# A change to a kernel

A Trainium2 kernel in Tile. Each change is traced through the code before it is run; then its result is given, and at the end why.

## The inputs

From the reference program:

~~~python
D_MODEL = 1024
BATCH = 1
SEQ = 512
DEPTH = 1
FOX_HEADS = 8
FOX_HEAD_DIM = 64
FOX_WIDTH = FOX_HEADS * FOX_HEAD_DIM
Q_BLOCK = 128
SSD_HEADS = 8
SSD_HEAD_DIM = 64
SSD_WIDTH = SSD_HEADS * SSD_HEAD_DIM
SSD_GROUPS = 2
SSD_STATE = 64
SSD_CONV = 4
SSD_CHUNK = 128
SSD_CONV_DIM = SSD_WIDTH + 2 * SSD_GROUPS * SSD_STATE
S5_GROUP = 16
S5_WIDTH = 512
S5_GROUPS = S5_WIDTH // S5_GROUP
S5_STATE = 64
D_FF = 2816
FFN_CONV = 3
N_BRANCH = 3
BRANCH_WIDTH = 512
ALPHA = (2 * DEPTH) ** 0.25
BETA = (8 * DEPTH) ** -0.25
LN_EPS = 1e-5
RMS_EPS = 1e-5
D_IN_PROJ = 3 * FOX_WIDTH + FOX_HEADS + SSD_WIDTH + SSD_CONV_DIM + SSD_HEADS + S5_WIDTH + N_BRANCH * D_MODEL
kernel_name = "fox_ssd_s5_gated_hybrid_deepnorm"
_first_inputs = setup_inputs
_narrow_inputs = setup_inputs
~~~

The reference program's inputs, by name, type and shape:

~~~text
x: float32 [1, 512, 1024]
w_in: float32 [1, 1024, 6416]
fox_f_bias: float32 [1, 8]
ssd_conv_w: float32 [1, 4, 768]
ssd_conv_b: float32 [1, 768]
ssd_dt_bias: float32 [1, 8]
ssd_a_log: float32 [1, 8]
ssd_d: float32 [1, 8]
ssd_norm_w: float32 [1, 512]
s5_a_re: float32 [1, 32, 64]
s5_a_im: float32 [1, 32, 64]
s5_b_re: float32 [1, 32, 64, 16]
s5_b_im: float32 [1, 32, 64, 16]
s5_c_re: float32 [1, 32, 16, 64]
s5_c_im: float32 [1, 32, 16, 64]
s5_log_step: float32 [1, 32]
s5_d: float32 [1, 512]
s5_w_glu: float32 [1, 512, 512]
s5_b_glu: float32 [1, 512]
w_branch: float32 [1, 3, 512, 1024]
b_gate: float32 [1, 3, 1024]
w_out: float32 [1, 1024, 1024]
ln1_g: float32 [1, 1024]
ln1_b: float32 [1, 1024]
ffn_w_up: float32 [1, 1024, 5632]
ffn_conv_w: float32 [1, 3, 5632]
ffn_conv_b: float32 [1, 5632]
ffn_w_down: float32 [1, 2816, 1024]
ln2_g: float32 [1, 1024]
ln2_b: float32 [1, 1024]
~~~

## The kernel

This version passes the check below. Parts that the changes do not touch are left out, as marked.

~~~python
from contextlib import ExitStack
import numpy as np
import concourse.bass as bass
import concourse.tile as tile
from concourse import mybir
from concourse._compat import with_exitstack
F32 = mybir.dt.float32
F32R = mybir.dt.float32r
I32 = mybir.dt.int32
AF = mybir.ActivationFunctionType
ALU = mybir.AluOpType
AX = mybir.AxisListType
P = 128
L = 512
D = 1024
KT = D // P
NB = L // P
H = 8
DFF = 2816
NF = DFF // P
ALPHA = 2.0 ** 0.25
EPS = 1e-5
BIG = 1e30
# ... lines 24 to 37 left out
for _n, _w in [("b_gate", 24), ("ssd_w", 24), ("ssd_b", 6), ("norm_w", 4), ("b_glu", 4),
               ("ln1_g", 8), ("ln1_b", 8), ("ffn_w", 132), ("ffn_b", 44),
               ("a_re", 16), ("a_im", 16), ("log_step", 16), ("a_log", 8), ("ssd_d", 8)]:
# ... lines 41 to 62 stand in the diff
        self.prefetch(self.used + 1 + self.ahead)
        self.used += 1
        return self.out[self.used - 1]
@with_exitstack
def hybrid_trunk_kernel(ctx: ExitStack, tc: tile.TileContext, a, out, taps=None):
    nc = tc.nc
    pe, dve, act, pool, sp = nc.tensor, nc.vector, nc.scalar, nc.gpsimd, nc.sync
    def tap(name, ap):
        if taps is not None and name in taps:
            sp.dma_start(out=taps[name], in_=ap)
    const = ctx.enter_context(tc.tile_pool(name="const", bufs=1))
    rawp = ctx.enter_context(tc.tile_pool(name="rawp", bufs=2))
    ringp = ctx.enter_context(tc.tile_pool(name="ringp", bufs=4))
# ... lines 76 to 81 stand in the diff
    def ps(shape=(P, 512)):
        return psp.tile(list(shape), F32, name="ps", tag="ps")
    def s2(shape, dt=F32, name="s2"):
# ... lines 85 to 90 stand in the diff
        return tiny.tile(list(shape), F32, name=name, tag=name, bufs=bufs)
    def tt(o, x, y, op, eng=None):
        (eng or dve).tensor_tensor(out=o, in0=x, in1=y, op=op)
    def ts(o, x, s1, op0, s2_=None, op1=None, eng=None):
        if op1 is None:
            (eng or dve).tensor_scalar(out=o, in0=x, scalar1=s1, scalar2=None, op0=op0)
        else:
            (eng or dve).tensor_scalar(out=o, in0=x, scalar1=s1, scalar2=s2_, op0=op0, op1=op1)
    def stt(o, x, s, y, op0, op1):
        dve.scalar_tensor_tensor(out=o, in0=x, scalar=s, in1=y, op0=op0, op1=op1)
    def split(hi, lo, x, scale=None):
        if scale is None:
            act.activation(hi, x, AF.Copy)
            tt(lo, x, hi.bitcast(F32), ALU.subtract)
        else:
            act.activation(hi, x, AF.Copy, scale=scale)
            stt(lo, x, scale, hi.bitcast(F32), ALU.mult, ALU.subtract)
    def mm3(o, w, x, first, last):
        pe.matmul(o, w[0], x[0], start=first, stop=False)
        pe.matmul(o, w[0], x[1], start=False, stop=False)
        pe.matmul(o, w[1], x[0], start=False, stop=last)
    def col(n, i, j=None):
        c0 = COLS[n][0]
        return cols[:, c0 + i:c0 + (i + 1 if j is None else j)]
    def last1(x):
        return x.rearrange("p (a o) -> p a o", o=1)
    plan = [(("u", j), a["w_u"][j]) for j in range(4)]
    plan += [(("xbc", j), a["w_xbc"][j]) for j in range(6)]
    plan += [(("z", j), a["w_z"][j]) for j in range(4)]
    plan += [(("v", j), a["w_v"][j]) for j in range(4)]
    for j in range(4):
        plan += [(("q", j), a["w_q"][j]), (("k", j), a["w_k"][j])]
    GLU_AT = 8
    gates = [(r, j) for j in range(KT) for r in range(3)]
    for n, (r, j) in enumerate(gates):
        if n == GLU_AT:
# ... lines 127 to 142 stand in the diff
    xraw = {}
    def load_x(k):
        xraw[k] = s2([P, L], name="xraw")
        sp.dma_start(out=xraw[k], in_=a["xT"][k])
    load_x(0)
    split(fd[0], fd[1], fdw)
    W.prefetch(1)
    split(xp[0][0], xp[0][1], xraw[0])
    load_x(1)
    split(xp[1][0], xp[1][1], xraw[1])
    load_x(2)
    W.prefetch(2)
# ... lines 155 to 157 left out
    ident = small([P, P], "ident")
    tri = small([P, P], "tri")
    def gemm_T(wid, consume):
        wh, wl = W.get(*wid)
        o = acc()
# ... lines 163 to 183 stand in the diff
        yield
    def fill_first():
        fps = ps([16, L])
        o = [acc() for _ in range(4)]
        for i in range(4):
            wh, wl = W.get("u", i)
            for kk in range(2):
                k = 2 * i + kk
                if k + 2 < KT:
                    split(xp[k + 2][0], xp[k + 2][1], xraw[k + 2])
                if k + 4 < KT:
                    load_x(k + 4)
                if k == 2:
                    sp.dma_start(out=fdc, in_=a["fd_cols"])
                    sp.dma_start(out=cols, in_=a["cols"])
                    sp.dma_start(out=ident, in_=a["ident"])
                mm3(fps, (fd[0][:, k, :], fd[1][:, k, :]), xp[k], k == 0, k == KT - 1)
# ... lines 201 to 207 stand in the diff
        V["fd_y"] = y
# ... lines 209 to 214 stand in the diff
    spl, cumt = small([P, 4, 16], "spl"), small([P, 4, 16], "cumt")
    drc = tc.dram_tile([16, L], F32, name="drc")
    hw = small([P, 30], "hw")
    hbg, hb_gate = small([P, 4], "hbg"), small([P, 24], "hb_gate")
    def fd_task():
        fd_y = V.pop("fd_y")
        y_ps = ps([P, 4, 16])
        for b in range(NB):
            pe.transpose(y_ps[:, b, :], fd_y[:, b * P:(b + 1) * P], ident[0:16, 0:16])
        S64 = [P, 64]
        yk = tmp(S64, "fdyk", 1)
        dve.tensor_copy(yk, y_ps.rearrange("p a b -> p (a b)"))
        e_, s_, s2_, p_ = (tmp(S64, "fd" + c_, 1) for c_ in "espq")
        stt(e_, yk, -1.0, yk, ALU.mult, ALU.max)
        act.activation(e_, e_, AF.Exp, scale=-1.0)
        wd = small([P, 16], "wd")
# ... lines 231 to 237 stand in the diff
        tt(s2_, s_, s_, ALU.mult)
        ts(p_, s2_, LOG1P[7], ALU.mult)
        for c_ in (6, 5, 4, 3, 2, 1):
            stt(p_, p_, LOG1P[c_], s2_, ALU.add, ALU.mult)
        stt(p_, p_, LOG1P[0], s_, ALU.add, ALU.mult)
# ... lines 243 to 249 stand in the diff
        ones = small([16, P], "ones")
        dve.memset(ones, 1.0)
        cum = s2([16, L], name="cum")
        init = None
        for b in range(NB):
            s = slice(b * P, (b + 1) * P)
            if b:
                init = tmp([16, 1], "cini", 4)
# ... lines 258 to 264 stand in the diff
            pe.transpose(ct_ps[:, b, :], cum[:, b * P:(b + 1) * P], ident[0:16, 0:16])
        dve.tensor_copy(cumt, ct_ps)
# ... lines 267 to 273 stand in the diff
        k, r, p, keep = (tmp(S16, "ex" + c_, 1) for c_ in "krpm")
        ki = tiny.tile(S16, I32, name="exi", tag="exi", bufs=1)
        ts(keep, x, EXP_LO, ALU.is_ge)
        ts(r, x, EXP_LO, ALU.max, EXP_HI, ALU.min)
        ts(k, r, LOG2E, ALU.mult, MAGIC, ALU.add)
        ts(k, k, MAGIC, ALU.subtract)
        stt(r, k, -LN2_HI, r, ALU.mult, ALU.add)
        stt(r, k, -LN2_LO, r, ALU.mult, ALU.add)
        ts(p, r, EXP_C[7], ALU.mult)
        for j in (6, 5, 4, 3, 2, 1):
            stt(p, p, EXP_C[j], r, ALU.add, ALU.mult)
        ts(p, p, 1.0, ALU.add)
        ts(k, k, 127.0, ALU.add, 8388608.0, ALU.mult)
        dve.tensor_copy(ki, k)
        tt(p, p, keep, ALU.mult)
# ... lines 289 to 300 left out
    def s5_const():
# ... lines 302 to 313 left out
        are, aim = col("a_re", 0, 16), col("a_im", 0, 16)
        ts(q_["lre"], are, -1e-4, ALU.min)
        exp_acc(q_["st"], col("log_step", 0, 16))
        tt(q_["x"], q_["lre"], q_["st"], ALU.mult)
        tt(q_["th"], aim, q_["st"], ALU.mult)
        ts(q_["k"], q_["th"], INV_TWO_PI, ALU.mult, MAGIC, ALU.add)
        ts(q_["k"], q_["k"], MAGIC, ALU.subtract)
        for c_ in (TWO_PI_HI, TWO_PI_MID, TWO_PI_LO):
            stt(q_["th"], q_["k"], -c_, q_["th"], ALU.mult, ALU.add)
        ts(q_["th"], q_["th"], PI_SAFE, ALU.min, -PI_SAFE, ALU.max)
        act.activation(q_["sn"], q_["th"], AF.Sin)
        act.activation(q_["hs"], q_["th"], AF.Sin, scale=0.5)
# ... lines 326 to 328 left out
        tt(q_["rho"], q_["rho"], q_["rho"], ALU.mult)
        tt(q_["cs"], q_["hs"], q_["hs"], ALU.mult)
# ... lines 331 to 337 stand in the diff
        tt(q_["den"], q_["den"], q_["x"], ALU.add)
        dve.reciprocal(q_["r2"], q_["den"])
# ... lines 340 to 345 left out
        tt(q_["x"], q_["x"], q_["y"], ALU.subtract)
# ... lines 347 to 359 left out
        t1, t2, t3, t4 = (s2([P, 16, 16]) for _ in range(4))
        tt(t1, bpr[:, 0], krb, ALU.mult)
        tt(t2, bpr[:, 1], kib, ALU.mult)
        tt(bb[:, 0], t1, t2, ALU.subtract)
        tt(t3, bpr[:, 1], krb, ALU.mult)
        tt(t4, bpr[:, 0], kib, ALU.mult)
        tt(bb[:, 1], t3, t4, ALU.add)
# ... lines 367 to 373 stand in the diff
        for _ in range(3):
            vr, vi = tmp(S16, "s5ur", 3), tmp(S16, "s5ui", 3)
# ... lines 376 to 383 left out
        while n < 64:
            for v_ in range(2):
# ... lines 386 to 394 left out
                tt(er[:, :, n:2 * n], e4[0][:, 0], e4[0][:, 1], ALU.subtract, pool)
                tt(ei[:, :, n:2 * n], e4[1][:, 0], e4[1][:, 1], ALU.add, pool)
            n *= 2
            if n < 64:
                vr, vi = tmp(S16, "s5ur", 3), tmp(S16, "s5ui", 3)
# ... lines 400 to 406 stand in the diff
        pr = slice(4 * qt, 4 * qt + 4)
        SH = [P, 4, 8, 16]
# ... lines 409 to 412 left out
        im_ = [s2(SH, name="s5I") for _ in range(2)]
# ... lines 414 to 416 left out
        tt(im_[0], t1, t2, ALU.subtract)
        t1, t2 = s2(SH), s2(SH)
# ... lines 419 to 425 stand in the diff
                r = slice(64 * hf, 64 * hf + 64)
                pj = 4 * qt + j
# ... lines 428 to 431 left out
        for hf in range(2):
            act.copy(gsb[:, :, hf, :], g_ps[hf])
        tt(gsb[96:128], gsb[96:128], dsk[96:128, qt].rearrange("p (a b c) -> p a b c", a=4, b=2), ALU.add)
        sp.dma_start(out=drg[0:128, P * qt:P * qt + P], in_=gsb.rearrange("p a b c -> p (a b c)"))
        it = []
        for v_ in range(2):
            tp = ps([P, 4, P])
            for jj in range(2):
                for ri in range(2):
                    pe.transpose(tp[:, 2 * jj + ri, :], im_[ri][:, 2 * v_ + jj].rearrange("p s h -> p (s h)"), ident)
# ... lines 442 to 448 stand in the diff
            sp.dma_start(out=mt, in_=bass.AP(drg.tensor, drg.offset + P * qt + 64 * v_,
                                             [[4 * P, P], [16 * 4 * P, 8], [1, 64]]))
            mts.append(mt)
        om = [s2(SH, name="s5O") for _ in range(2)]
# ... lines 453 to 455 left out
        tt(om[0], t1, t2, ALU.add, pool)
        t1, t2 = s2(SH), s2(SH)
# ... lines 458 to 470 stand in the diff
        dru = tc.dram_tile([P, 512], F32, name="dru%d" % qt)
        sp.dma_start(out=dru, in_=up.rearrange("p s c -> p (s c)"))
        s5u[qt] = dru
    def u_load(qt):
        uu = s2([P, 8, 64], name="s5U")
        src = s5u[qt].rearrange("(g h) (s c) -> s h g c", h=16, c=64)
        for s_ in range(8):
            sp.dma_start(out=uu[16 * s_:16 * s_ + 16], in_=src[s_])
# ... lines 479 to 485 stand in the diff
        Er, Ei = SC["E"][qt // 2]
        v = ps([P, 2, 4, 64])
        for j in range(4):
            for hf in range(2):
                r = slice(64 * hf, 64 * hf + 64)
# ... lines 491 to 501 left out
        tt(wv[:, 1], tb[:, 0], tb[:, 1], ALU.subtract)
        sc = s2([P, 2, 256], name="s5S")
        rh = SC["rho"][qt // 2][:, pr].rearrange("p a c -> p (a c)")
# ... lines 505 to 511 stand in the diff
        sr, si = sv[:, 0, :, 0:63], sv[:, 1, :, 0:63]
        er, ei = Er[:, pr, 0:63], Ei[:, pr, 0:63]
        ta, tb = s2([P, 2, 4, 63]), s2([P, 2, 4, 63])
        tt(ta[:, 0], sr, er, ALU.mult)
        tt(ta[:, 1], si, ei, ALU.mult)
        tt(xx[:, 0, :, 1:64], ta[:, 0], ta[:, 1], ALU.subtract)
# ... lines 518 to 524 stand in the diff
                g = 2 * j + hf
                r = slice(64 * hf, 64 * hf + 64)
                pe.matmul(y[hf][:, j, :], mm_[g], uu[:, g, :], start=True, stop=False)
                for ri in range(2):
                    pe.matmul(y[hf][:, j, :], om[ri][r, j].rearrange("p t h -> p (t h)"), xx[r, ri, j, :],
                              start=False, stop=(ri == 1))
# ... lines 531 to 557 stand in the diff
        for jj in range(2):
            j = 2 * i + jj
            o = acc()
            for k in range(4):
                s = slice((4 * jj + k) * P, (4 * jj + k + 1) * P)
                mm3(o, (wh[:, s], wl[:, s]), s5y[k][1], k == 0, k == 3)
            th = s2([P, L], name="gth")
            act.activation(th, o, AF.Tanh, scale=0.25, bias=hbg[:, j:j + 1])
            r = s2([P, L], name="yc")
            stt(r, th, 1.0, s5y[j][0], ALU.add, ALU.mult)
            rv = r.rearrange("p (s c) -> p c s", c=64)
            ycT.append(pair("yc"))
            hv, lv = (x_.rearrange("p (c s) -> p c s", s=8) for x_ in ycT[j])
# ... lines 571 to 576 stand in the diff
            c_ = s2([P, L], name="cv")
            act.activation(c_, o, AF.Identity, scale=hw[:, 4 * j + 3:4 * j + 4], bias=hw[:, 24 + j:25 + j])
            for d_ in (1, 2, 3):
                stt(c_[:, d_:], o[:, :L - d_], hw[:, 4 * j + 3 - d_:4 * j + 4 - d_], c_[:, d_:], ALU.mult, ALU.add)
            th = s2([P, L], name="cvt")
            act.activation(th, c_, AF.Tanh)
            r = s2([P, L], name="xbc")
            stt(r, th, 1.0, c_, ALU.add, ALU.mult)
            xbc[j] = r
        return f
    def z_consume(b, o):
        th = s2([P, L], name="zth")
        act.activation(th, o, AF.Tanh, scale=0.5)
        z_ = s2([P, L], name="z")
# ... lines 591 to 597 left out
    def ssd_chunk(c):
# ... lines 599 to 605 left out
        for g in range(2):
            r = slice(64 * g, 64 * g + 64)
            pe.matmul(cbp[g], xbc[4][r, t], xbc[5][r, t], start=True, stop=True)
# ... lines 609 to 612 left out
        for j in range(4):
            pe.transpose(xps[:, j, :], xbc[j][:, t], ident)
# ... lines 615 to 618 left out
        tt(xd, xv, b8(col("ssd_d", 0, 8)), ALU.mult)
        if c < NB - 1:
            bps = ps([P, P])
# ... lines 622 to 628 stand in the diff
            for h in range(4):
                ts(d_[:, h, :], arow[g][:, h, :], acs[:, 4 * g + h:4 * g + h + 1], ALU.subtract, 0.0, ALU.min)
            act.activation(d_, d_, AF.Exp)
            df.append(d_)
        ea = tmp([P, 8], "ea")
        act.activation(ea, acs, AF.Exp)
        if c < NB - 1:
            de = tmp([P, 8], "de")
            for g in range(2):
                tt(de[:, 4 * g:4 * g + 4], arow[g][:, :, P - 1], acs[:, 4 * g:4 * g + 4], ALU.subtract)
            act.activation(de, de, AF.Exp)
            cd = tmp([P, 4], "cd")
# ... lines 641 to 653 stand in the diff
        ysum = s2(S8, name="ysum")
        tt(ysum, yp, xd, ALU.add)
        if c:
            yo = [ps([P, 4, 64]) for _ in range(2)]
            for g in range(2):
                r = slice(64 * g, 64 * g + 64)
                pe.matmul(yo[g].rearrange("p a b -> p (a b)"), xbc[5][r, t],
                          st["s"][r].rearrange("p a b -> p (a b)"), start=True, stop=True)
            yof = s2(S8, name="yof")
            for g in range(2):
                h4 = slice(4 * g, 4 * g + 4)
                tt(yof[:, h4], yo[g], last1(ea[:, h4]).to_broadcast([P, 4, 64]), ALU.mult)
            tt(ysum, ysum, yof, ALU.add)
        if c < NB - 1:
            sps = ps([P, 4, 64])
            for g in range(2):
                r = slice(64 * g, 64 * g + 64)
# ... lines 671 to 682 left out
        ss = tmp([P, 2], "ss")
        junk = s2([P, 256], name="junk")
# ... lines 685 to 691 stand in the diff
        yn = s2(S8, name="yn")
        for g in range(2):
# ... lines 694 to 700 stand in the diff
            tp = ps([P, L])
            for b in range(NB):
                pe.transpose(tp[:, b * P:(b + 1) * P], yb_tok[b].rearrange("p a b -> p (a b)")[:, j * P:(j + 1) * P],
                             ident)
            r = s2([P, L], name="yT")
            act.activation(r, tp, AF.Copy, scale=col("norm_w", j))
# ... lines 707 to 713 stand in the diff
            qT[j] = s2([P, L], name="qT")
            act.mul(qT[j], o, -0.125)
        return f
    def k_consume(j):
        def f(o):
            kT[j] = s2([P, L], name="kT")
            act.copy(kT[j], o)
        return f
    def v_consume(b, o):
        vt[b] = s2([P, L], name="v")
# ... lines 724 to 726 left out
    fox_units = [(h, i) for h in range(H) for i in range(NB)]
    def fox_rel(u):
        h, i = fox_units[u]
# ... lines 730 to 733 left out
        pool.affine_select(out=rel[:, i * P:n], in_=rel[:, i * P:n], pattern=[[-1, P]], compare_op=ALU.is_ge,
                           fill=BIG, base=0, channel_multiplier=1)
# ... lines 736 to 748 left out
        act.activation(sc, sc, AF.Exp, scale=-1.0, bias=mn, accum_out=fx["sm", h][:, i:i + 1])
        fx["sc", u] = sc
    def fox_tr(u):
        h, i = fox_units[u]
        n = (i + 1) * P
        sc = fx.pop(("sc", u))
        tp = ps([P, n])
        for b in range(i + 1):
            pe.transpose(tp[:, b * P:(b + 1) * P], sc[:, b * P:(b + 1) * P], ident)
        pt = s2([P, n], name="pt")
        act.copy(pt, tp)
        fx["pt", u] = pt
    def fox_pv(u):
        h, i = fox_units[u]
        if i == 0:
            fx["y", h] = ps([P, 4, 64])
        yp = fx["y", h]
        pt = fx.pop(("pt", u))
        for b in range(i + 1):
            pe.matmul(yp[:, i, :], pt[:, b * P:(b + 1) * P], vt[b][:, 64 * h:64 * h + 64],
                      start=(b == 0), stop=(b == i))
        if i == NB - 1:
            rc = tmp([P, 4], "rc")
            dve.reciprocal(rc, fx.pop(("sm", h)))
            if h % 2 == 0:
                fx["ya", h // 2] = s2([P, 4, 2, 64], name="ya")
            tt(fx["ya", h // 2][:, :, h % 2, :], fx.pop(("y", h)), last1(rc).to_broadcast([P, 4, 64]), ALU.mult)
    def fox_out(j):
        ya = fx.pop(("ya", j))
        tp = ps([P, L])
        for b in range(NB):
            pe.transpose(tp[:, b * P:(b + 1) * P], ya[:, b].rearrange("p a b -> p (a b)"), ident)
        yaT.append(pair("ya"))
        r = s2([P, L], name="yaf")
        act.copy(r, tp)
        split(yaT[j][0], yaT[j][1], r)
        tap("ya%d" % j, r)
# ... lines 786 to 809 stand in the diff
        def f(o):
            g = s2([P, L], name="gate")
            act.activation(g, o, AF.Tanh, scale=0.5, bias=hb_gate[:, 8 * r + j:8 * r + j + 1])
            gt[r, j] = g
# ... lines 814 to 910 stand in the diff
            r = s2([P, L], name="cv3")
            act.activation(r, o, AF.Identity, scale=col("ffn_w", w0 + 2), bias=col("ffn_b", ch))
            for d_ in (1, 2):
                stt(r[:, d_:], o[:, :L - d_], col("ffn_w", w0 + 2 - d_), r[:, d_:], ALU.mult, ALU.add)
            return r
        def ffn_consume(j, ov, og):
            v_ = conv3(ov, j)
            g_ = conv3(og, NF + j)
            act.activation(g_, g_, AF.Silu)
            tt(v_, v_, g_, ALU.mult)
            hT[j] = pair("hT")
            split(hT[j][0], hT[j][1], v_)
        def up(o, wt, t):
            for k in range(KT):
                s = slice(k * P, (k + 1) * P)
                mm3(o[:, t], (wt[0][:, s], wt[1][:, s]), (x1T[k][0][:, t], x1T[k][1][:, t]), k == 0, k == KT - 1)
        def down(o, wt, i):
            for kk in range(2):
                k = 2 * i + kk
                s = slice(kk * 512, (kk + 1) * 512)
                for b in range(NB):
                    t = slice(b * P, (b + 1) * P)
                    hh, hl = hT[k][0][:, t], hT[k][1][:, t]
# ... lines 934 to 956 stand in the diff
            sp.dma_start(out=w, in_=a["w_dn"][1, i])
            for kk in range(2):
                r_ = pair("res")
# ... lines 960 to 973 stand in the diff
        for b in range(NB):
            t = slice(b * P, (b + 1) * P)
            for i in range(NF // 2 - NR, NF // 2):
                for kk in range(2):
                    k = 2 * i + kk
                    wh, wl = res[k - NF + 2 * NR]
                    hh, hl = hT[k][0][:, t], hT[k][1][:, t]
# ... lines 981 to 1008 stand in the diff
def _tiles_t(w, c0, n):
# ... lines 1010 to 1019 left out
def layout(i):
# ... lines 1021 to 1039 left out
    dn = g["ffn_w_down"][0]
    d["w_dn"] = c(np.stack([_tiles_n(dn, 0), _tiles_n(dn, 512)]))
# ... lines 1042 to 1044 left out
    keep = np.repeat(np.array([1, 0], np.float32), 8)
# ... lines 1046 to 1089 left out
~~~

## The check

Each version is built for the chip and then run in the instruction-level simulator with its race detector on. The run must end, and the outputs must be finite and agree with the reference within bounds. A version can fail by a data race, a semaphore race, a deadlock, NaN or inf, wrong values, a read of memory that it has not written, or a refusal by the build. The simulator fills memory that was never written with NaN and refuses most reads of bytes that still belong to an earlier tile. Tile gives a tile its slot at its first write; tiles of one tag take their slots in the order in which the code first writes them, while other ready work may be reordered; a deadlock over slots is found when the kernel is built.

## Change 1, to the kernel above

~~~diff
--- before.py
+++ after.py
@@ -41,22 +41,34 @@
     COLS[_n] = (_c, _c + _w)
     _c += _w
 NCOLS = _c
-NSLOT = 76
+NSLOT = 60
+DNLAG = 2
 class Stream:
-    def __init__(self, tc, raw, ring, ahead, plan):
+    def __init__(self, tc, raw, ring, ahead, plan, slots, keep):
         self.tc, self.nc, self.raw, self.ring, self.ahead = tc, tc.nc, raw, ring, ahead
+        self.slots, self.keep = slots, keep
         self.plan, self.out, self.made, self.used = plan, [], 0, 0
     def prefetch(self, n):
         nc = self.nc
         while self.made < min(n, len(self.plan)):
-            with self.tc.high_priority():
-                w = self.raw.tile([P, 1024], F32, name="wraw", tag="wraw")
-                nc.sync.dma_start(out=w, in_=self.plan[self.made][1])
+            key, src = self.plan[self.made]
+            w = self.raw.tile([P, 1024], F32, name="wraw", tag="wraw")
+            nc.sync.dma_start(out=w, in_=src)
+            if key in self.keep:
+                r = []
+                for hf in range(2):
+                    hi, lo = (self.slots.tile([P, 512], F32R, name="wk" + c_, tag="s2") for c_ in "hl")
+                    ws = w[:, hf * 512:(hf + 1) * 512]
+                    nc.scalar.activation(hi, ws, AF.Copy)
+                    nc.vector.tensor_tensor(out=lo, in0=ws, in1=hi.bitcast(F32), op=ALU.subtract)
+                    r.append((hi, lo))
+            else:
                 hi = self.ring.tile([P, 1024], F32R, name="whi", tag="whi")
                 lo = self.ring.tile([P, 1024], F32R, name="wlo", tag="wlo")
                 nc.scalar.activation(hi, w, AF.Copy)
                 nc.vector.tensor_tensor(out=lo, in0=w, in1=hi.bitcast(F32), op=ALU.subtract)
-            self.out.append((hi, lo))
+                r = (hi, lo)
+            self.out.append(r)
             self.made += 1
     def get(self, *key):
         assert self.plan[self.used][0] == key, (self.plan[self.used][0], key)
@@ -76,6 +88,7 @@
     accp = ctx.enter_context(tc.tile_pool(name="accp", bufs=4, space=bass.MemoryType.PSUM))
     psp = ctx.enter_context(tc.tile_pool(name="psp", bufs=4, space=bass.MemoryType.PSUM))
     tiny = ctx.enter_context(tc.tile_pool(name="tiny", bufs=1))
+    xpool = ctx.enter_context(tc.tile_pool(name="xpool", bufs=4))
     half = ctx.enter_context(tc.tile_pool(name="half", bufs=NSLOT))
     def acc(shape=(P, 512)):
         return accp.tile(list(shape), F32, name="acc", tag="acc")
@@ -85,6 +98,9 @@
         return half.tile(list(shape), dt, name=name, tag="s2")
     def pair(name):
         return s2([P, L], F32R, name=name + "h"), s2([P, L], F32R, name=name + "l")
+    def x_tiles(name):
+        t = [tuple(xpool.tile([P, 4, L], F32R, name=name + c_, tag="x8") for c_ in "hl") for _ in range(2)]
+        return t, [(t[k // 4][0][:, k % 4, :], t[k // 4][1][:, k % 4, :]) for k in range(KT)]
     def small(shape, name, dt=F32):
         return const.tile(list(shape), dt, name=name, tag=name)
     def tmp(shape, name, bufs=2):
@@ -127,16 +143,17 @@
             plan += [(("glu", i), a["w_glu"][i]) for i in range(2)]
         plan += [(("gate", r, j), a["w_gate"][8 * r + j])]
     plan += [(("br", r, i), a["w_branch"][r, i]) for i in range(4) for r in range(3)]
-    plan += [(("out", p_, k), a["w_out"][k]) for p_ in range(2) for k in range(KT)]
+    plan += [(("out", k), a["w_out"][k]) for k in range(KT)]
     for j in range(NF):
         plan += [(("val", j), a["w_up"][j]), (("ffg", j), a["w_up"][NF + j])]
-        if j % 2 and j > 1:
-            plan += [(("dn", 0, j // 2 - 1), a["w_dn"][0, j // 2 - 1])]
-    plan += [(("dn", 0, NF // 2 - 1), a["w_dn"][0, NF // 2 - 1])]
+        if j % 2 and j >= 2 * DNLAG + 1:
+            plan += [(("dn", 0, j // 2 - DNLAG), a["w_dn"][0, j // 2 - DNLAG])]
+    plan += [(("dn", 0, i), a["w_dn"][0, i]) for i in range(NF // 2 - DNLAG, NF // 2)]
     NR = 4
+    keep = {("out", k) for k in range(KT)}
     plan += [(("dn", 1, i), a["w_dn"][1, i]) for i in range(NF // 2 - NR)]
-    W = Stream(tc, rawp, ringp, 2, plan)
-    xp = [pair("xt") for _ in range(KT)]
+    W = Stream(tc, rawp, ringp, 2, plan, half, keep)
+    _, xp = x_tiles("xt")
     fdw = s2([P, KT, 16], name="fdw")
     sp.dma_start(out=fdw, in_=a["w_fd"])
     fd = s2([P, KT, 16], F32R, name="fdh"), s2([P, KT, 16], F32R, name="fdl")
@@ -163,21 +180,23 @@
         for k in range(KT):
             s = slice(k * P, (k + 1) * P)
             mm3(o, (wh[:, s], wl[:, s]), xp[k], k == 0, k == KT - 1)
+            if k == 3:
+                yield
         consume(o)
+        yield
     def gemm_N(nm, consume):
         o = [acc() for _ in range(NB)]
-        for i in range(4):
-            wh, wl = W.get(nm, i)
-            for kk in range(2):
-                k = 2 * i + kk
-                s = slice(kk * 512, (kk + 1) * 512)
-                for b in range(NB):
-                    t = slice(b * P, (b + 1) * P)
-                    xh, xl = xp[k][0][:, t], xp[k][1][:, t]
-                    pe.matmul(o[b], xh, wh[:, s], start=(k == 0), stop=False)
-                    pe.matmul(o[b], xh, wl[:, s], start=False, stop=False)
-                    pe.matmul(o[b], xl, wh[:, s], start=False, stop=(k == KT - 1))
-            if i < 3:
+        for k in range(KT):
+            if k % 2 == 0:
+                wh, wl = W.get(nm, k // 2)
+            s = slice((k % 2) * 512, (k % 2 + 1) * 512)
+            for b in range(NB):
+                t = slice(b * P, (b + 1) * P)
+                xh, xl = xp[k][0][:, t], xp[k][1][:, t]
+                pe.matmul(o[b], xh, wh[:, s], start=(k == 0), stop=False)
+                pe.matmul(o[b], xh, wl[:, s], start=False, stop=False)
+                pe.matmul(o[b], xl, wh[:, s], start=False, stop=(k == KT - 1))
+            if k < KT - 1:
                 yield
         for b in range(NB):
             consume(b, o[b])
@@ -201,7 +220,8 @@
                 for j in range(4):
                     s = slice(kk * 512 + j * P, kk * 512 + (j + 1) * P)
                     mm3(o[j], (wh[:, s], wl[:, s]), xp[k], k == 0, k == KT - 1)
-            yield
+                if k < KT - 1:
+                    yield
         sp.dma_start(out=tri, in_=a["tri"])
         y = s2([16, L], name="fd_y")
         ts(y, fps, fdc[:, 0:1], ALU.add, fdc[:, 1:2], ALU.mult)
@@ -209,6 +229,7 @@
         for j in range(4):
             u_consume(j, o[j])
         ts(hw, col("ssd_w", 0, 30), 0.5, ALU.mult)
+        yield
     V = {}
     Wt = {}
     mhalf = small([P, 4], "mhalf")
@@ -231,7 +252,7 @@
         dve.memset(wd[:, 0:8], -1.0)
         act.activation(wd[:, 8:16], col("a_log", 0, 8), AF.Exp)
         ts(wd[:, 8:16], wd[:, 8:16], -1.0, ALU.mult)
-        yield
+        yield 1
         ts(s_, e_, 2.0, ALU.add)
         dve.reciprocal(s_, s_)
         tt(s_, s_, e_, ALU.mult)
@@ -243,7 +264,7 @@
         stt(spl.rearrange("p a b -> p (a b)"), yk, 0.0, p_, ALU.max, ALU.add)
         ld = small([P, 4, 16], "ld")
         tt(ld, spl, wd.rearrange("p (o a) -> p o a", o=1).to_broadcast([P, 4, 16]), ALU.mult)
-        yield
+        yield 1
         ld_ps = ps([16, L])
         for b in range(NB):
             pe.transpose(ld_ps[:, b * P:(b + 1) * P], ld[:, b, :], ident)
@@ -258,7 +279,7 @@
                 tt(init, cum[:, b * P - 1:b * P], fdc[:, 2:3], ALU.mult)
             dve.tensor_tensor_scan(out=cum[:, s], data0=ones, data1=ld_ps[:, s],
                                    initial=init if b else 0.0, op0=ALU.mult, op1=ALU.add)
-        yield
+        yield 1
         sp.dma_start(out=drc, in_=cum)
         ct_ps = ps([P, 4, 16])
         for b in range(NB):
@@ -267,7 +288,7 @@
         ts(hbg, col("b_glu", 0, 4), 0.5, ALU.mult)
         ts(hb_gate, col("b_gate", 0, 24), 0.5, ALU.mult)
         V["cum"] = True
-        yield
+        yield 1
     S16 = [P, 16]
     SC = {}
     def exp_acc(o, x):
@@ -331,7 +352,7 @@
         ts(q_["cs"], q_["cs"], -2.0, ALU.mult, 1.0, ALU.add)
         tt(q_["ar"], q_["mag"], q_["cs"], ALU.mult)
         tt(q_["ai"], q_["mag"], q_["sn"], ALU.mult)
-        yield
+        yield 2
         ts(q_["nre"], q_["ar"], 1.0, ALU.subtract)
         tt(q_["den"], q_["lre"], q_["lre"], ALU.mult)
         tt(q_["x"], aim, aim, ALU.mult)
@@ -367,7 +388,7 @@
         ncim = s2([P, 16, 16], name="s5ncim")
         ts(ncim, cpr[:, 1], -1.0, ALU.mult)
         SC.update(Tr=Tr, Ti=Ti, bb=bb, ncim=ncim, cre=cpr[:, 0], dsk=dsk)
-        yield
+        yield 2
         E_ = [(s2([P, 8, 64], name="s5Er"), s2([P, 8, 64], name="s5Ei")) for _ in range(2)]
         rho_ = [s2([P, 8, 64], name="s5rho") for _ in range(2)]
         ur, ui = q_["cs"], q_["sn"]
@@ -400,7 +421,7 @@
                 cmul(vr, vi, ur, ui, ur, ui, S16, pool, "cc")
                 ur, ui = vr, vi
         SC.update(E=E_, rho=rho_)
-        yield
+        yield 2
     s5m, s5u, s5y = {}, {}, {}
     def s5_prep(qt):
         Tr, Ti, bb, ncim, cre, dsk = (SC[n] for n in ("Tr", "Ti", "bb", "ncim", "cre", "dsk"))
@@ -419,7 +440,7 @@
         tt(t1, pw(Tr, 1), ch(bb[:, 1, pr]), ALU.mult)
         tt(t2, pw(Ti, 1), ch(bb[:, 0, pr]), ALU.mult)
         tt(im_[1], t1, t2, ALU.add)
-        yield
+        yield 3
         g_ps = [ps([P, 4, 16]) for _ in range(2)]
         for j in range(4):
             for hf in range(2):
@@ -442,7 +463,7 @@
             i_ = s2([P, 2, 2, P], name="s5IT")
             act.copy(i_.rearrange("p a b c -> p (a b) c"), tp)
             it += [i_[:, 0], i_[:, 1]]
-        yield
+        yield 2
         mm_, mts = [], []
         for v_ in range(2):
             mt = s2([P, 8, 64], name="s5Mt")
@@ -458,13 +479,13 @@
         tt(t1, pw(Tr, 0), ch(ncim[:, pr]), ALU.mult, pool)
         tt(t2, pw(Ti, 0), ch(cre[:, pr]), ALU.mult, pool)
         tt(om[1], t1, t2, ALU.subtract, pool)
-        yield
+        yield 2
         for v_ in range(2):
             m_ = s2([P, 4, 8, 16], name="s5M")
             pool.tensor_copy(m_.rearrange("p g t h -> p t g h"), mts[v_].rearrange("p t (g h) -> p t g h", h=16))
             mm_ += [m_[:, g].rearrange("p t h -> p (t h)") for g in range(4)]
         s5m[qt] = (mm_, it, om)
-        yield
+        yield 2
     def u_consume(qt, o):
         up = s2([P, 8, 64], name="up")
         act.copy(up.rearrange("p s c -> p c s"), o.rearrange("p (c s) -> p c s", s=8))
@@ -479,7 +500,7 @@
         s5u[qt] = uu
     def s5_run(qt):
         u_load(qt)
-        yield
+        yield 2
         mm_, it, om = s5m.pop(qt)
         uu = s5u.pop(qt)
         pr = slice(4 * (qt % 2), 4 * (qt % 2) + 4)
@@ -505,7 +526,7 @@
         for ri in range(2):
             dve.tensor_tensor_scan(out=sc[:, ri, :], data0=rh, data1=w[:, ri, :], initial=0.0,
                                    op0=ALU.mult, op1=ALU.add)
-        yield
+        yield 2
         xx = s2([P, 2, 4, 64], name="s5X")
         dve.memset(xx[:, :, :, 0:1], 0.0)
         sv = sc.rearrange("p r (a c) -> p r a c", c=64)
@@ -518,7 +539,7 @@
         tt(tb[:, 0], sr, ei, ALU.mult)
         tt(tb[:, 1], si, er, ALU.mult)
         tt(xx[:, 1, :, 1:64], tb[:, 0], tb[:, 1], ALU.add)
-        yield
+        yield 2
         y = [ps([P, 4, 64]) for _ in range(2)]
         for hf in range(2):
             for j in range(4):
@@ -531,27 +552,26 @@
         ysb = s2([P, 4, 2, 64], name="s5Y")
         for hf in range(2):
             act.copy(ysb[:, :, hf, :], y[hf])
-        yield
+        yield 2
         dry = tc.dram_tile([P, 512], F32, name="dry%d" % qt)
         dst = dry.rearrange("(g h) (t c) -> t h g c", h=16, c=64)
         for t in range(8):
             sp.dma_start(out=dst[7 - t], in_=ysb[16 * t:16 * t + 16].rearrange("p a b c -> p (a b) c"))
-        yield
-        yield
+        yield 4
         yt = s2([P, 512], name="s5yt")
         sp.dma_start(out=yt, in_=dry)
-        yield
+        yield 2
         g1, g2 = s2([P, 512]), s2([P, 512], name="s5g2")
         tt(g1, yt, yt, ALU.mult, pool)
         ts(g1, g1, 0.044715, ALU.mult, 1.0, ALU.add, eng=pool)
         tt(g1, g1, yt, ALU.mult, pool)
-        yield
+        yield 2
         act.activation(g1, g1, AF.Tanh, scale=GELU_C)
         gy = pair("gy")
         stt(g2, g1, 1.0, yt, ALU.add, ALU.mult)
         split(gy[0], gy[1], g2)
         s5y[qt] = (g2, gy)
-        yield
+        yield 2
     ycT = []
     def glu_unit(i):
         wh, wl = W.get("glu", i)
@@ -571,6 +591,7 @@
             split(hv, lv, rv, 0.25)
             tap("yc%d" % j, ycT[j][0].bitcast(F32))
             tap("ycl%d" % j, ycT[j][1].bitcast(F32))
+            yield
     xbc, zt = {}, {}
     def xbc_consume(j):
         def f(o):
@@ -622,7 +643,7 @@
             pe.transpose(bps, xbc[4][:, t], ident)
             bsb = s2([P, P], name="bsb")
             act.copy(bsb, bps)
-        yield
+        yield 2
         df = []
         for g in range(2):
             d_ = s2([P, 4, P], name="df")
@@ -641,13 +662,13 @@
             for g in range(2):
                 r = slice(64 * g, 64 * g + 64)
                 act.activation(cd[r], arow[g][r, :, P - 1], AF.Exp)
-        yield
+        yield 2
         for g in range(2):
             tt(df[g], df[g], cbm[:, g, :].rearrange("p (o l) -> p o l", o=1).to_broadcast([P, 4, P]), ALU.mult)
         if c < NB - 1:
             xde = s2(S8, name="xde")
             tt(xde, xdt, b8(de), ALU.mult, pool)
-        yield
+        yield 2
         yp = ps([P, 8, 64])
         for h in range(8):
             pe.matmul(yp[:, h, :], df[h // 4][:, h % 4, :], xdt[:, h, :], start=True, stop=True)
@@ -685,7 +706,7 @@
         for g in range(2):
             act.activation(junk, yz[:, 4 * g:4 * g + 4, :].rearrange("p a b -> p (a b)"), AF.Square,
                            accum_out=ss[:, g:g + 1])
-        yield
+        yield 2
         ts(ss, ss, 1.0 / 256, ALU.mult, EPS, ALU.add, eng=pool)
         rs = tmp([P, 2], "rs")
         tt(rs, ss, mhalf[:, 0:2], ALU.pow, pool)
@@ -694,7 +715,7 @@
             ts(yn[:, 4 * g:4 * g + 4, :], yz[:, 4 * g:4 * g + 4, :], rs[:, g:g + 1], ALU.mult)
         yb_tok[c] = yn
         tap("yn%d" % c, yn)
-        yield
+        yield 2
     ybT = []
     def yb_task():
         for j in range(4):
@@ -707,7 +728,7 @@
             ybT.append(pair("yb"))
             split(ybT[j][0], ybT[j][1], r)
             if j % 2:
-                yield
+                yield 2
     qT, kT, vt = {}, {}, {}
     def q_consume(j):
         def f(o):
@@ -786,24 +807,24 @@
     def fox_task():
         nu = len(fox_units)
         pend = []
-        for u in range(-6, nu + 3):
+        for u in range(-6, nu + 6):
+            if 0 <= u - 4 < nu:
+                fox_pv(u - 4)
+                h, i = fox_units[u - 4]
+                if i == NB - 1 and h % 2:
+                    pend.append((u + 1, h // 2))
             if 0 <= u - 2 < nu:
-                fox_pv(u - 2)
-                h, i = fox_units[u - 2]
-                if i == NB - 1 and h % 2:
-                    pend.append((u, h // 2))
-            if 0 <= u - 1 < nu:
-                fox_tr(u - 1)
+                fox_tr(u - 2)
             if 0 <= u < nu:
                 fox_score(u)
             if 0 <= u + 6 < nu:
                 fox_rel(u + 6)
             if pend and u > pend[0][0]:
                 fox_out(pend.pop(0)[1])
-            if u >= 0 and u % 2:
-                yield
+            if u >= 0:
+                yield 1
         while pend:
-            yield
+            yield 1
             fox_out(pend.pop(0)[1])
     gt, mT = {}, []
     def gate_consume(r, j):
@@ -814,97 +835,122 @@
         return f
     def merge(i):
         ybr = [yaT, ybT, ycT]
-        wb = [W.get("br", r, i) for r in range(3)]
-        for jj in range(2):
-            j = 2 * i + jj
-            m = None
-            for r in range(3):
+        m = [None, None]
+        for r in range(3):
+            wb = W.get("br", r, i)
+            for jj in range(2):
+                j = 2 * i + jj
                 o = acc()
                 for k in range(4):
                     s = slice((4 * jj + k) * P, (4 * jj + k + 1) * P)
-                    mm3(o, (wb[r][0][:, s], wb[r][1][:, s]), ybr[r][k], k == 0, k == 3)
+                    mm3(o, (wb[0][:, s], wb[1][:, s]), ybr[r][k], k == 0, k == 3)
                 g = gt.pop((r, j))
                 stt(g, g, 1.0, o, ALU.add, ALU.mult)
-                if m is not None:
-                    tt(g, g, m, ALU.add, pool)
-                m = g
+                if r:
+                    tt(g, g, m[jj], ALU.add, pool if r == 1 else dve)
+                m[jj] = g
+        for jj in range(2):
             mT.append(pair("mT"))
-            split(mT[j][0], mT[j][1], m, 0.5)
+            split(mT[2 * i + jj][0], mT[2 * i + jj][1], m[jj], 0.5)
     def fillers():
         yield from fill_first()
         for j in range(6):
-            gemm_T(("xbc", j), xbc_consume(j))
-            yield
+            yield from gemm_T(("xbc", j), xbc_consume(j))
         yield from gemm_N("z", z_consume)
         yield from gemm_N("v", v_consume)
         for j in range(4):
-            gemm_T(("q", j), q_consume(j))
-            yield
-            gemm_T(("k", j), k_consume(j))
-            yield
+            yield from gemm_T(("q", j), q_consume(j))
+            yield from gemm_T(("k", j), k_consume(j))
         for n, (r, j) in enumerate(gates):
             if n == GLU_AT:
                 for i in range(2):
-                    glu_unit(i)
-                    yield
-            gemm_T(("gate", r, j), gate_consume(r, j))
-            yield
+                    yield from glu_unit(i)
+            yield from gemm_T(("gate", r, j), gate_consume(r, j))
     def output_and_ffn():
+        HS = [slice(0, 512), slice(512, 1024)]
         def bcast_row(nm):
             r = [s2([P, 512], name=nm) for _ in range(2)]
             for hf in range(2):
                 sp.dma_start(out=r[hf], in_=a[nm][:, hf * 512:(hf + 1) * 512].broadcast_to([P, 512]))
             return r
         ln1g, ln1b = bcast_row("ln1_g"), bcast_row("ln1_b")
-        x1T = [pair("x1T") for _ in range(KT)]
+        x1g, x1T = x_tiles("x1T")
         drx = [tc.dram_tile([P, D], F32, name="drx%d" % b) for b in range(NB)]
-        HS = [slice(0, 512), slice(512, 1024)]
-        def norm_stats(r):
-            bs = tmp([P, 2, 6], "bs", 4)
-            for hf in range(2):
-                dve.bn_stats(out=bs[:, hf, :], in_=r[hf])
+        def bn(bs, hf, r):
+            dve.bn_stats(out=bs[:, hf, :], in_=r)
+        def norm_scalars(bs):
             mv = tmp([P, 2], "mv", 4)
             dve.bn_aggr(out=mv, in_=bs)
             rs = tmp([P, 1], "lrs", 4)
-            ts(rs, mv[:, 1:2], EPS, ALU.add)
+            ts(rs, mv[:, 1:2], EPS, ALU.add, eng=pool)
             tt(rs, rs, mhalf[:, 0:1], ALU.pow, pool)
             return mv[:, 0:1], rs
         def norm1(b, o):
             xr = [s2([P, 512], name="xr") for _ in range(2)]
+            bs = tmp([P, 2, 6], "bs", 4)
             for hf in range(2):
                 sp.dma_start(out=xr[hf], in_=a["x"][b * P:(b + 1) * P, HS[hf]])
+            yield 1
+            for hf in range(2):
                 stt(xr[hf], xr[hf], ALPHA, o[hf], ALU.mult, ALU.add)
-            mean, rs = norm_stats(xr)
+                bn(bs, hf, xr[hf])
+            mean, rs = norm_scalars(bs)
+            xh = [s2([P, 512], name="xh") for _ in range(2)]
+            for hf in range(2):
+                ts(xh[hf], xr[hf], mean, ALU.subtract, rs, ALU.mult)
+            yield 1
             t = slice(b * P, (b + 1) * P)
             for hf in range(2):
-                xh = s2([P, 512], name="xh")
-                ts(xh, xr[hf], mean, ALU.subtract, rs, ALU.mult)
                 tp = ps([P, 4, P])
                 for kk in range(4):
-                    pe.transpose(tp[:, kk, :], xh[:, kk * P:(kk + 1) * P], ident)
+                    pe.transpose(tp[:, kk, :], xh[hf][:, kk * P:(kk + 1) * P], ident)
+                f = s2([P, 4, P], name="x1f")
                 for kk in range(4):
                     k = 4 * hf + kk
-                    f = tmp([P, P], "x1f", 4)
-                    act.activation(f, tp[:, kk, :], AF.Identity, scale=col("ln1_g", k), bias=col("ln1_b", k))
-                    split(x1T[k][0][:, t], x1T[k][1][:, t], f)
+                    if kk % 2:
+                        act.activation(f[:, kk, :], tp[:, kk, :], AF.Identity, scale=col("ln1_g", k),
+                                       bias=col("ln1_b", k))
+                    else:
+                        ts(f[:, kk, :], tp[:, kk, :], col("ln1_g", k), ALU.mult, col("ln1_b", k), ALU.add)
+                split(x1g[hf][0][:, :, t], x1g[hf][1][:, :, t], f)
+            yield 1
+            for hf in range(2):
                 x1 = s2([P, 512], name="x1")
-                tt(x1, xh, ln1g[hf], ALU.mult, pool)
+                tt(x1, xh[hf], ln1g[hf], ALU.mult, pool)
                 tt(x1, x1, ln1b[hf], ALU.add, pool)
                 sp.dma_start(out=drx[b][:, HS[hf]], in_=x1)
-        for p_ in range(2):
-            o = [[acc() for _ in range(2)] for _ in range(2)]
+            yield 1
+        def out_block(b, wo):
+            o = [acc() for _ in range(2)]
+            t = slice(b * P, (b + 1) * P)
             for k in range(KT):
-                wh, wl = W.get("out", p_, k)
-                for bb_ in range(2):
-                    t = slice((2 * p_ + bb_) * P, (2 * p_ + bb_ + 1) * P)
-                    mh, ml = mT[k][0][:, t], mT[k][1][:, t]
-                    for hf in range(2):
-                        s = slice(hf * 512, (hf + 1) * 512)
-                        pe.matmul(o[bb_][hf], mh, wh[:, s], start=(k == 0), stop=False)
-                        pe.matmul(o[bb_][hf], mh, wl[:, s], start=False, stop=False)
-                        pe.matmul(o[bb_][hf], ml, wh[:, s], start=False, stop=(k == KT - 1))
-            for bb_ in range(2):
-                norm1(2 * p_ + bb_, o[bb_])
+                if b == 0:
+                    wo.append(W.get("out", k))
+                mh, ml = mT[k][0][:, t], mT[k][1][:, t]
+                for hf in range(2):
+                    wh, wl = wo[k][hf]
+                    pe.matmul(o[hf], mh, wh, start=(k == 0), stop=False)
+                    pe.matmul(o[hf], mh, wl, start=False, stop=False)
+                    pe.matmul(o[hf], ml, wh, start=False, stop=(k == KT - 1))
+                if k % 2:
+                    yield
+            return o
+        def advance(g):
+            if g is not None:
+                next(g, None)
+        wo, prev = [], None
+        for b in range(NB):
+            gen = out_block(b, wo)
+            cur = None
+            while True:
+                try:
+                    next(gen)
+                except StopIteration as e:
+                    cur = e.value
+                    break
+                advance(prev)
+            prev = norm1(b, cur)
+            advance(prev)
         hT = {}
         def conv3(o, ch):
             w0 = 3 * ch
@@ -934,23 +980,29 @@
                     pe.matmul(o[b], hh, wt[0][:, s], start=(k == 0), stop=False)
                     pe.matmul(o[b], hh, wt[1][:, s], start=False, stop=False)
                     pe.matmul(o[b], hl, wt[0][:, s], start=False, stop=(k == NF - 1))
+        first = [("val", 0), ("ffg", 0), ("val", 1), ("ffg", 1)]
+        wt, o2 = [], []
+        for n_ in first:
+            wt.append(W.get(*n_))
+            o2.append(acc())
+            up(o2[-1], wt[-1], slice(0, 3 * P))
+            advance(prev)
+        for i in range(4):
+            up(o2[i], wt[i], slice(3 * P, L))
+            if i % 2:
+                ffn_consume(i // 2, o2[i - 1], o2[i])
         dn0 = None
-        wt = [W.get(n_, j) for j in range(1) for n_ in ("val", "ffg")]
-        o2 = [acc() for _ in range(2)]
-        for hf in range(2):
-            for i in range(2):
-                up(o2[i], wt[i], slice(hf * 256, (hf + 1) * 256))
-        ffn_consume(0, o2[0], o2[1])
-        for j in range(1, NF):
+        for j in range(2, NF):
             ov = acc()
             up(ov, W.get("val", j), slice(0, L))
             og = acc()
             up(og, W.get("ffg", j), slice(0, L))
             ffn_consume(j, ov, og)
-            if j % 2 and j > 1:
+            if j % 2 and j >= 2 * DNLAG + 1:
                 if dn0 is None:
                     dn0 = [ps() for _ in range(NB)]
-                down(dn0, W.get("dn", 0, j // 2 - 1), j // 2 - 1)
+                i = j // 2 - DNLAG
+                down(dn0, W.get("dn", 0, i), i)
         res = []
         for i in range(NF // 2 - NR, NF // 2):
             w = rawp.tile([P, 1024], F32, name="wraw", tag="wraw")
@@ -960,14 +1012,17 @@
                 split(r_[0], r_[1], w[:, HS[kk]])
                 res.append(r_)
         ln2g, ln2b = bcast_row("ln2_g"), bcast_row("ln2_b")
-        down(dn0, W.get("dn", 0, NF // 2 - 1), NF // 2 - 1)
+        for i in range(NF // 2 - DNLAG, NF // 2):
+            down(dn0, W.get("dn", 0, i), i)
         rr = []
         for b in range(NB):
             r = [s2([P, 512], name="r") for _ in range(2)]
             for hf in range(2):
                 sp.dma_start(out=r[hf], in_=drx[b][:, HS[hf]])
             stt(r[0], r[0], ALPHA, dn0[b], ALU.mult, ALU.add)
-            rr.append(r)
+            bs = tmp([P, 2, 6], "bs", 4)
+            bn(bs, 0, r[0])
+            rr.append((r, bs))
         dn1 = [acc() for _ in range(NB)]
         for i in range(NF // 2 - NR):
             down(dn1, W.get("dn", 1, i), i)
@@ -981,28 +1036,45 @@
                     pe.matmul(dn1[b], hh, wh, start=False, stop=False)
                     pe.matmul(dn1[b], hh, wl, start=False, stop=False)
                     pe.matmul(dn1[b], hl, wh, start=False, stop=(k == NF - 1))
-            r = rr[b]
+            r, bs = rr[b]
             stt(r[1], r[1], ALPHA, dn1[b], ALU.mult, ALU.add)
-            mean, rs = norm_stats(r)
+            bn(bs, 1, r[1])
+            mean, rs = norm_scalars(bs)
             for hf in range(2):
                 stt(r[hf], r[hf], mean, ln2g[hf], ALU.subtract, ALU.mult)
                 stt(r[hf], r[hf], rs, ln2b[hf], ALU.mult, ALU.add)
                 sp.dma_start(out=out[b * P:(b + 1) * P, HS[hf]], in_=r[hf])
     def memsets():
         pool.memset(mhalf, -0.5)
-        yield
-    tasks = [(0, memsets()), (1, s5_const()), (4, fd_task())]
-    tasks += [(4 + 3 * qt, s5_prep(qt)) for qt in range(4)]
-    tasks += [(7 + 3 * qt, s5_run(qt)) for qt in range(4)]
-    tasks += [(13 + 3 * c, ssd_chunk(c)) for c in range(NB)]
-    tasks += [(29, yb_task()), (20, fox_task())]
+        yield 1
+    tasks = [(0, memsets()), (1, s5_const()), (8, fd_task())]
+    tasks += [(8 + 6 * qt, s5_prep(qt)) for qt in range(4)]
+    tasks += [(14 + 6 * qt, s5_run(qt)) for qt in range(4)]
+    tasks += [(26 + 6 * c, ssd_chunk(c)) for c in range(NB)]
+    tasks += [(58, yb_task()), (40, fox_task())]
+    def drive(fill, tasks):
+        live = [[u, g] for u, g in tasks]
+        unit = 0
+        for _ in fill:
+            for e in list(live):
+                if e[0] <= unit:
+                    n = next(e[1], None)
+                    if n is None:
+                        live.remove(e)
+                    else:
+                        e[0] = unit + n
+            unit += 1
+        while live:
+            for e in list(live):
+                if e[0] <= unit:
+                    n = next(e[1], None)
+                    if n is None:
+                        live.remove(e)
+                    else:
+                        e[0] = unit + n
+            unit += 1
     with tc.manual_schedule():
-        live = []
-        for unit, _ in enumerate(fillers()):
-            live += [g for u, g in tasks if u == unit]
-            live = [g for g in live if next(g, "end") != "end"]
-        while live:
-            live = [g for g in live if next(g, "end") != "end"]
+        drive(fillers(), tasks)
         for i in range(4):
             merge(i)
         output_and_ffn()
~~~

### Trace

1. Hunks in order.
- `NSLOT` goes from 76 to 60, and `DNLAG` is added. `Stream` takes `slots` and `keep`. Kept items go to four `s2` tiles of [P,512] instead of `whi`/`wlo`, and `high_priority` is dropped.
- New `xpool` has tag `x8`, 4 bufs of [P,4,L]. `x_tiles` builds `xp`, later `x1T`.
- The plan lists `("out", k)` once, and `dn` lags by `DNLAG`.
- `gemm_T`, `gemm_N` and `fill_first` yield more often, about once per k or half product.
- Task yields become `yield n`. `glu_unit` yields per jj.
- `fox_task` runs tr at u-2 and pv at u-4.
- `merge` takes one weight at a time.
- `output_and_ffn`: `norm1` becomes a generator, `out_block` keeps its weights, four accumulators open the FFN, and `bn` runs per half.
- `tasks` gets new start units, and `drive` replaces the old loop.

2. Space. One `s2` slot is 512*4 = 2048 bytes. Dropping 16 slots frees 32768 bytes per partition. `xpool` takes 4 * 4*512*4 = 32768 bytes. The tiny tag `x1f` (4 * 512 bytes) goes away. The total does not grow. This closes on `NSLOT = 60`.

3. `x_tiles` a second time. `x1T` needs four `x8` slots, all held by `xp`. The last readers of `xp` are the gate products, which end with the fillers. The first write to `x1g` is the split in `norm1(0)`, after `merge`. No cycle arises.

4. Kept weights. Can 60 slots hold the output phase? In `merge(3)`: branches 24, remaining gates 6, `mT` 12 growing to 16, and out 0 and 1 prefetched at 8, so at most 54. In block 0: `mT` 16, ln1 rows 4 and out weights 32 make 52. `norm1` adds `xr` 2, `xh` 2, `f` 2 and `x1` 2, at most 60 even if none were released early. `out_block` yields at k = 1, 3, 5, 7, so the four advances finish `norm1(b-1)` before `norm1(b)` starts. It fits.

5. Ring at the FFN start. `wt` holds val0, ffg0, val1 and ffg1, which is all 4 slots. `get("val", 1)` already prefetches val2, whose `hi` needs val0's slot, released by `up(o2[0], wt[0], slice(3 * P, L))` later in the code. Is there a cycle?
- That second pass on PE needs block 3 of `x1T`. Its split is issued in the advance after ffg0, ahead of val2's conversion on both ACT and DVE.
- `o2[2]` and `o2[3]` need the accumulators of block 3, read by `stt(xr[hf], ...)` in the advance after val0.
- ffg1's conversion was issued at `get("ffg", 0)`, into a free slot.
PE therefore reaches the release without the blocked ACT and DVE work. No cycle.

6. PSUM in the split `up`. Columns 0..383 complete all k before the group for columns 384..511 starts. The Trainium skill's PSUM page says a `first_mm` clears bits over the bank and leaves data. The first group is finished by then, so its sums survive.

7. Operands. `ts(rs, mv[:, 1:2], EPS, ALU.add, eng=pool)` reads SBUF, which GpSimd may do. `ts(f[:, kk, :], tp[:, kk, :], ...)` on DVE has one PSUM input and [P,1] SBUF scalars, which is legal. The `merge` adds on pool take only `g` and `m[jj]`, both SBUF.

8. `drive`. A task runs when `e[0] <= unit`, and a value of None removes it. Every task yield printed carries a number. Left-out lines may hold others, and that cannot be read here. Each unit's tasks run after one filler yield: yield number 1 gives unit 0, yield number 2 gives unit 1.

9. Name dependencies at the new units.
- `fill_first` yields after k = 0..6 and once at the end, so its end is unit 7. `fd_task` at 8 pops `V["fd_y"]`, already set.
- `s5_prep(0)` runs at 8, 11, 13 and 15, and the visit at 15 sets `s5m[0]`. `s5_run(0)` does `u_load` at 14 and pops `s5m` at 16. This holds, and the offset of 6 repeats for qt = 3: set at 33, popped at 34.
- `s5_const` starts at 1, then 3 and 5, so `SC` is complete before 8.

10. Who writes the tiles that `s5_const` reads at unit 1? Its first segment, before `yield 2`, has `are, aim = col("a_re", 0, 16), col("a_im", 0, 16)`, then `ts(q_["lre"], are, -1e-4, ALU.min)` and `exp_acc(q_["st"], col("log_step", 0, 16))`. `col` returns a slice of `cols`. The printed load is in `fill_first`: `if k == 2:` then `sp.dma_start(out=cols, in_=a["cols"])`.

11. That order by hand.
Before the change, the yield stood in the i loop. Yield 1 came after k = 0, 1 (unit 0) and yield 2 after k = 2, 3 (unit 1). The load of `cols` was issued before `s5_const` began.
After the change, the yield is per k: `if k < KT - 1:` / `yield`. Yield 1 follows k = 0, and unit 0 runs `memsets`. Yield 2 follows k = 1, and unit 1 runs the first segment of `s5_const`. Only the third resumption reaches k = 2 and issues the load. The other starts were doubled (4 to 8, 7 to 14, 20 to 40), but `(1, s5_const())` was not.

12. Could something still order the load first? Tile derives dependencies from the access history in the traced order. When `ts(q_["lre"], are, ...)` is traced, `cols` has no earlier write, so there is no read-after-write edge; the later DMA can only be ordered after the read. `cols` comes from no other printed load; lines 155 to 157 are left out, and a second load of it there would make the one at k == 2 pointless. The read therefore takes bytes that nothing has written.

13. Others at early units: `fdc` and `ident` are also loaded at k == 2. `fdc` is first used after k = 7 and `ident` in `fd_task` at 8, so both are safe. `mhalf` is written at unit 0.

14. Fox depth. `sc` and `pt` each live about one unit longer, adding perhaps two slots. The total over left-out tiles such as `rel` cannot be formed, so a slot deadlock there remains only possible.

15. Weighing. The read of `cols` in `s5_const` ahead of its only printed write is fixed by trace order, holds on every schedule and is met near the kernel's start. NaN downstream would be its consequence, but the unwritten read comes first. Slot pressure is secondary. The expected result is failure by a read of never-written memory.

Verdict before the run: it reads memory that it has not written, or goes out of bounds (chance of passing: 4 in 100).

### Result

The version deadlocked.

~~~text
DeadlockException: Deadlock detected!
Tile ln2_g_7200 (needed by I-7202, InstDMACopy from kernel.py::874) is waiting for a slot of tag 's2' of pool 'half' (bufs=60); all of that tag's slots are held by hTh_5300, hTh_5362, hTh_5438, hTh_5514, hTh_5590, hTh_5666, hTh_5776, hTh_5852, hTh_5958, hTh_6034, hTh_6140, hTh_6216, hTh_6322, hTh_6398, hTh_6504, hTh_6580, hTh_6686, hTh_6762, hTh_6868, hTh_6944, hTh_7050, hTh_7126, hTl_5301, hTl_5363, hTl_5439, hTl_5515, hTl_5591, hTl_5667, hTl_5777, hTl_5853, hTl_5959, hTl_6035, hTl_6141, hTl_6217, hTl_6323, hTl_6399, hTl_6505, hTl_6581, hTl_6687, hTl_6763, hTl_6869, hTl_6945, hTl_7051, hTl_71 [cut]
If the tiles on a line above must be live at the same time, raise bufs= for their tag or give some of them another tag.
  line 1158, in kernel: with tile.TileContext(nc) as tc:
~~~

## Trying a fix

`ln2_g_7200` finds no free `s2` slot among 60. The message prints 22 `hTh` holders, then `hTl` names until it is cut. `hT` holds 44 tiles until the `dn1` products; `r_ = pair("res")`, run eight times, adds 16 kept for the last `dn1` loop, making 60. Four ln2 rows and eight `r` tiles follow them in the code: 72 in all. `NSLOT = 60` set this off: moving `x1T` freed nothing at this late point. A repair that holds all 72 at once must find 12 slots. `xpool` is idle after the last `up`, and its four tiles hold exactly eight pairs, so `res` belongs there; `NSLOT` and `NR` stay. Separately, steps 10 to 12 hold: `cols` is read at unit 1, while its printed load follows at k = 2. Start unit 2 cures that ordering.

~~~diff
--- before.py
+++ after.py
@@ -1004,12 +1004,11 @@
                 i = j // 2 - DNLAG
                 down(dn0, W.get("dn", 0, i), i)
-        res = []
+        _, res = x_tiles("res")
         for i in range(NF // 2 - NR, NF // 2):
             w = rawp.tile([P, 1024], F32, name="wraw", tag="wraw")
             sp.dma_start(out=w, in_=a["w_dn"][1, i])
             for kk in range(2):
-                r_ = pair("res")
+                r_ = res[2 * i + kk - NF + 2 * NR]
                 split(r_[0], r_[1], w[:, HS[kk]])
-                res.append(r_)
         ln2g, ln2b = bcast_row("ln2_g"), bcast_row("ln2_b")
         for i in range(NF // 2 - DNLAG, NF // 2):
@@ -1048,5 +1047,5 @@
         pool.memset(mhalf, -0.5)
         yield 1
-    tasks = [(0, memsets()), (1, s5_const()), (8, fd_task())]
+    tasks = [(0, memsets()), (2, s5_const()), (8, fd_task())]
     tasks += [(8 + 6 * qt, s5_prep(qt)) for qt in range(4)]
     tasks += [(14 + 6 * qt, s5_run(qt)) for qt in range(4)]
~~~

The tail now takes at most 44 + 4 + 8 = 56 `s2` slots. The four `x8` slots are freed by `up` calls that precede the new splits in code, so no cycle arises, and no space is added. `s5_const` runs at units 2, 4 and 6, after the load and before `s5_prep` at 8. What remains is a fault behind the build stop, in left-out lines or in simulated values; a pass is likelier than not. Chance of passing: 80 in 100.

The patched version passed the check.

The run confirms the two edits together: the tail fits its slots and no other fault shows; the patched version was not run on a chip. Moving `res` cures the deadlock for the check. The start at unit 2 was not tested alone, so its need is not proven by a run. A load of `cols` at `k == 0` would order it too.

## Why change 1 failed

The rule that decides the case comes from the check's description and the message: a tile waits until a slot of its tag is released, and a cycle of such waits stops the build. Before the change, `NSLOT` of 76 covered the 72 tiles of the tail; 60 do not, and the first release of an `hT` slot, by `down(dn1, ...)`, comes after the first writes of all 72 in the code. For `cols`, the rule is that a read traced before the only printed write has no edge to that write; the old per-i yield had issued the load first.

On a chip. The build stops while the instructions are being ordered, so no program exists and nothing reaches a chip.

The trace in hindsight. Step 4 counted `s2` slots only up to `norm1` and closed with "It fits". No step visited the FFN tail, from `res = []` to `rr.append((r, bs))`. Step 2 compared bytes and took an unchanged total as enough, although 16 slots had moved to a tag that `res` did not use. Step 14 looked for slot pressure only in the fox tasks.

Step 15 ranked the faults wrongly: a deadlock over slots is found while the kernel is built, before any simulated read, so it comes ahead of the `cols` read.

The second fault, in steps 10 to 12, is consistent with the printed code: `(1, s5_const())` issues reads of `cols` before the load at `k == 2`. The patched version does not have it, since `(2, s5_const())` starts after that load. What the check would have said of it alone was not run.

To carry over. When a change lowers the slot count of a shared tag, for instance because some tiles moved to another pool, count the live tiles of that tag in every phase that uses it, here also the FFN tail, and not only the bytes.
